# A change to a kernel

A Trainium2 kernel in raw Bass. Each change is traced through the code before it is run; then its result is given, and at the end why.

## The inputs

From the reference program:

~~~python
D_MODEL = 1024
BATCH = 1
SEQ = 256
DEPTH = 2
CTX_LEN = 256
GRID_W = 64
EPS = 1e-6
N_MOD = 9
D_FF = 2816
FNET_GROUPS = 4
FNET_GROUP_DIM = 128
FNET_DIM = FNET_GROUPS * FNET_GROUP_DIM
NA_HEADS = 8
NA_HEAD_DIM = 64
NA_DIM = NA_HEADS * NA_HEAD_DIM
NA_KH = 8
NA_KW = 16
AB_IN_DIM = FNET_DIM + 3 * NA_DIM
AB_OUT_DIM = FNET_DIM + NA_DIM
MLA_HEADS = 8
MLA_NOPE = 128
MLA_ROPE = 64
MLA_V = 128
MLA_Q_RANK = 384
MLA_KV_RANK = 128
MLA_IN_DIM = MLA_Q_RANK + MLA_KV_RANK + MLA_ROPE
ROPE_BASE = 10000.0
Q_BLOCK = 128
N_EVEN = (DEPTH + 1) // 2
N_ODD = DEPTH // 2
DEPTH_2 = 1
ATTN_GROUPS = ((128, 1), (512, 4), (2048, 16))
N_ATTN_GROUPS = 3
HEADS_PER_GROUP = 8
HEAD_DIM_A = 64
ATTN_GROUP_WIDTH = HEADS_PER_GROUP * HEAD_DIM_A
ATTN_QKV_WIDTH = N_ATTN_GROUPS * ATTN_GROUP_WIDTH
DN_HEADS = 8
DN_HEAD_DIM = 128
DN_WIDTH = DN_HEADS * DN_HEAD_DIM
CONV_WIDTH = 4
CHUNK = 64
N_EXPERT_GROUPS = 4
EXPERTS_PER_GROUP = 4
N_EXPERTS = N_EXPERT_GROUPS * EXPERTS_PER_GROUP
def setup_inputs(seed=0):
    out = dict(first_inputs(seed))
    for name, value in second_inputs(seed + 1).items():
        if name != "x":
            out[name + "_2"] = value
    return out
def setup_inputs(seed=0):
    import zlib
    import numpy as np
    out = dict(_drawn_inputs(seed))
    spreads = {}
    factors = {'norm_g': 3.672,
     'ab_rpb': 8.0,
     'mla_g_q': 8.0,
     'mla_g_kv': 8.0,
     'q_norm_2': 5.176,
     'k_norm_2': 8.0,
     'dn_out_norm_2': 2.88,
     'b_router_group_2': 5.364,
     'b_router_expert_2': 8.0,
     'norm_ple_2': 18.278}
    for name, (base, spread) in spreads.items():
        noise = np.random.default_rng([zlib.crc32(name.encode()), seed]).standard_normal(out[name].shape)
        drawn = base * np.exp(spread * noise) if base else spread * noise
        out[name] = __import__('jax').numpy.asarray(drawn.astype(out[name].dtype))
    for name, factor in factors.items():
        out[name] = (out[name] * factor).astype(out[name].dtype)
    return out
~~~

## The kernel

This version passes the check below. Parts that the changes do not touch are left out, as marked.

~~~python
from contextlib import ExitStack, contextmanager
import numpy as np
import concourse.bass as bass
from concourse import mybir
F32 = mybir.dt.float32
F32R = mybir.dt.float32r
ALU = mybir.AluOpType
ACT = mybir.ActivationFunctionType
AX = mybir.AxisListType
P = 128
D = 1024
KT = D // P
SEQ = 256
TOK = 2 * SEQ
QT = SEQ // P
# ... lines 16 to 20 left out
NEG = -1e30
# ... lines 22 to 46 left out
FIRST, COUNT, READS = {}, {}, {}
# ... lines 48 to 84 left out
def host_constants():
    i = np.arange(P)
    eye = np.eye(P)
    half = (i[:, None] // 64 == i[None, :] // 64).astype(float)
# ... lines 89 to 109 left out
    add = [np.where(o, 0.0, NEG) for o in ok]
# ... lines 111 to 113 left out
    up = np.where(i[None, :] >= i[:, None], 0.0, NEG)
# ... lines 115 to 129 left out
def chunk_maker(inputs):
# ... lines 131 to 139 left out
    def up(g, u):
# ... lines 141 to 181 left out
def host_inputs(inputs):
    f = {k: np.asarray(v) for k, v in inputs.items()}
    cols = lambda v: v.reshape(-1, P).T
# ... lines 185 to 199 left out
    bias = np.where(inside, f["ab_rpb"][0][:, ri, ci], np.float32(NEG))
    bias = bias.reshape(8, QT, P, SEQ).transpose(2, 0, 1, 3)
    tall = lambda w: w.reshape(KT, P, -1).transpose(1, 0, 2).reshape(P, -1)
    w_small = np.concatenate([tall(f["w_in_2"][0][:, 8704:8720]), tall(np.concatenate(
# ... lines 204 to 206 left out
    out.update(params=np.concatenate([params[n] for n, _ in PARAMS], 1), x_t=x, bias=bias,
               ple=feat(f["p_2"][0, 0]), w_small=w_small)
    return {k: np.ascontiguousarray(v) for k, v in out.items()}
PHASES = ["ada", "ffn0", "mixer_a", "ffn1", "ffn2", "mla", "ffn3", "final", "attn_b", "delta", "merge", "moe", "ple"]
def build_program(nc, dram, out, last_phase="ple"):
    ctx = ExitStack()
    phases = PHASES[:PHASES.index(last_phase) + 1]
    with ctx:
        def sb(name, shape, dt=F32):
            return ctx.enter_context(nc.sbuf_tensor(name, shape, dt))
        def sem(name):
            return ctx.enter_context(nc.semaphore(name))
        x = sb("x", [P, KT, TOK])
        raw = [sb(f"raw{s}", [P, UNIT]) for s in range(SLOTS)]
        whi = [sb(f"whi{s}", [P, UNIT], F32R) for s in range(SLOTS)]
        wlo = [sb(f"wlo{s}", [P, UNIT], F32R) for s in range(SLOTS)]
        H = KT * TOK
        A = FF_TILES * TOK
        h_at = nc.sbuf_base
        h_all = sb("h_all", [P, 2 * H], F32R)
        a_at = nc.sbuf_base
        a_all = sb("a_all", [P, 2 * A], F32R)
        assert h_at % 32 == 0 and a_at == h_at + 8 * H and nc.sbuf_base == a_at + 8 * A
        base = sb("base", [P, 3 * P])
        par = sb("par", [P, NPAR])
        gbuf = [sb(f"gbuf{j}", [P, TOK]) for j in range(2)]
        std = [sb(f"std{j}", [P, TOK]) for j in range(2)]
        sqb = gbuf
        small_hi, small_lo = sb("small_hi", [P, 288], F32R), sb("small_lo", [P, 288], F32R)
# ... lines 236 to 242 stand in the diff
        hwork = nc.alloc_sbuf_tensor_at("hwork", [P, 2 * H], F32, offset=h_at)
        def W(at, *shape):
            n = int(np.prod(shape))
            return view(work[:, at:at + n], shape)
        def R(at, *shape):
            n = int(np.prod(shape))
            return view(a_all[:, at:at + n], shape)
        def view(ap, shape):
            if len(shape) == 1:
                return ap
            if len(shape) == 2:
                return ap.rearrange("p (a b) -> p a b", a=shape[0])
            return ap.rearrange("p (a b c) -> p a b c", a=shape[0], b=shape[1])
        h_hi, h_lo = (view(h_all[:, j * H:(j + 1) * H], (KT, TOK)) for j in range(2))
# ... lines 257 to 263 left out
        lin = ctx.enter_context(nc.psum_tensor("lin", [P, 4, 512], F32))
# ... lines 265 to 268 left out
        units_done = sem("units_done")
        lin_read = [sem(f"lin_read{b}") for b in range(4)]
# ... lines 271 to 273 left out
        def S(name):
            if name not in made:
                made[name] = sem(name)
            return made[name]
        A_U, A_Q, A_K, A_V = (j * 2048 for j in range(4))
        A_DFT, A_BIAS, A_FV, A_P, A_PT, A_CAT = 8192, 9472, 13568, 14592, 15616, 16640
        M_CQ, M_CKV, M_KR, M_QR = 0, 768, 1280, 1792
        M_CQH, M_CQL, M_CKH, M_CKL = 2816, 3584, 4352, 4864
        M_KRR, M_QRR, M_QN, M_KN, M_V, M_P, M_PT, M_ROPE, M_O = (
            5376, 5888, 6912, 8960, 13056, 17152, 18176, 19200, 19840)
        B_QK, B_V, B_BANDS, B_P, B_PT, B_OA = 0, 6144, 9216, 10368, 11904, 13440
        OA_HI, OA_LO = 20480, 21504
        D_CV, D_Z, D_A, D_T, D_TT, D_Q1, D_AT, D_TMP = 0, 6144, 8192, 10240, 12288, 14336, 16384, 18432
        C_GATE, C_M, C_MH, C_ML, OB_HI, OB_LO = 10240, 14336, 16384, 18432, 0, 2048
        h_wide = view(hwork[:, 0:H], (KT, TOK))
        def delta_table(n):
            return h_wide[:, n // 2, SEQ + (n % 2) * P:SEQ + (n % 2 + 1) * P]
        def softmax_items(kind):
            items = []
            for h in range(8):
                half, t2 = slice(64 * (h % 2), 64 * (h % 2) + 64), h // 2
                for qt in range(QT):
                    q0 = qt * P
                    if kind == "window":
                        q, k, v = W(A_Q, 4, TOK), W(A_K, 4, TOK), W(A_V, 4, 512)
                        bias = W(A_BIAS, 8, QT * SEQ)[:, h, qt * SEQ:(qt + 1) * SEQ]
# ... lines 300 to 346 left out
        NORMS = {
            "ffn0": (0, TOK, "load"), "mixer_a": (1, TOK, "down0"), "ffn1": (2, TOK, "ab_out"),
            "ffn2": (3, TOK, "down1"), "mla": (4, TOK, "down2"), "ffn3": (5, SEQ, "mla_o"),
            "final": (6, SEQ, "down3"), "attn_b": (7, SEQ, "final"), "moe": (8, SEQ, "b_out"),
            "ple": (9, SEQ, "exp_down"),
        }
        def squares_of(phase):
            return W(4096, KT, TOK) if NORMS[phase][2] in ("ab_out", "mla_o", "b_out") else h_wide
        def norm_gain(phase, k, s):
            if phase in ("ffn0", "mixer_a", "ffn1", "ffn2", "mla", "ffn3"):
# ... lines 357 to 362 stand in the diff
            return 12 if stage.startswith("down") else 16 if stage == "exp_down" else 4
        def width(stage, j):
            return 6 * P if stage.startswith("down") and j % 3 == 2 else SIZES[stage]
        beta, alpha, minus_abs, soft, decay_rate, gate = (
            view(small[:, 32:48], (2, 8)), view(small[:, 48:64], (2, 8)), view(small[:, 64:80], (2, 8)),
            view(small[:, 80:96], (2, 8)), small[:, 96:104], view(small[:, 112:128], (2, 8)))
        cum, minus_cum, tail, grown, minus_grown = (
            view(small[:, 128:144], (2, 8)), view(small[:, 144:160], (2, 8)), small[:, 160:168],
            small[:, 168:176], small[:, 176:184])
        v_rows = view(hwork[:, H:2 * H], (KT, TOK))[:, :, SEQ:TOK]
# ... lines 373 to 379 left out
        def scalar_delta(act, group_norm):
            with act.Fori(0, 6) as i:
                for j in range(4):
                    act.wait_ge(lin_read[j], i + READS["b_conv"][j] + 1)
                    act.activation(wide(W(D_CV, 24, SEQ)[:, bass.ds(i * 4 + j, 1)]), gbuf[j % 2][:, 0:SEQ], ACT.Silu)\
                        .then_inc(S("conv_done"), 1)
            with act.Fori(0, 2) as i:
                for j in range(4):
                    act.wait_ge(units_done, i * 4 + FIRST["b_z"] + j + 1)
                    act.activation(wide(W(D_Z, 8, SEQ)[:, bass.ds(i * 4 + j, 1)]), lin[:, j, 0:SEQ], ACT.Silu)\
                        .then_inc(lin_read[j], 1)
# ... lines 391 to 410 left out
            for m in range(4 * LEVELS):
# ... lines 412 to 414 left out
                act.activation(W(D_Q1, 2, 512)[:, m % 2], lin[:, m % 2], ACT.Copy).then_inc(S("q1_read"), 1)
            act.wait_ge(S("delta_o_read"), 4)
            group_norm("delta_out")
        def vector_delta(dve, own, link, parts, begin, through, split, group_norm):
            def conv_turn(i, j):
# ... lines 420 to 425 left out
                dve.wait_ge(units_done, i * 4 + FIRST["b_conv"] + j + 1)
# ... lines 427 to 433 left out
                ins.then_inc(lin_read[j], 1)
# ... lines 435 to 450 left out
            dve.tensor_tensor(tail, pair[0][:, 1, 16:24], cum[:, 0], ALU.subtract).then_inc(S("cum_ready"), 1)
            dve.wait_ge(S("grown_ready"), 1)
            link(dve.scalar_tensor_tensor(minus_grown, grown, -1.0, beta[:, 1], ALU.mult, ALU.mult))
            for r in range(6):
                dve.wait_ge(S("turn_full"), r + 1)
                for c in range(4):
                    h, n = (2 * r + c // 2, c % 2) if r < 4 else (4 * (r - 4) + c, 0)
                    dst = v_rows[:, h, n * P:(n + 1) * P] if r < 4 else k_tail[:, h]
# ... lines 459 to 461 left out
            dve.wait_ge(S("delta_tables_in"), 16)
# ... lines 463 to 536 left out
        def vector_moe(dve, own, link):
# ... lines 538 to 540 left out
            dve.wait_ge(S("desc_in"), 16)
# ... lines 542 to 553 left out
            dve.tensor_tensor(r_exp, gl, b4(gmax), ALU.subtract).then_inc(S("router_step"), 1)
# ... lines 555 to 565 left out
            dve.tensor_tensor(e2, m2, m1, ALU.subtract).then_inc(S("router_step"), 1)
# ... lines 567 to 580 left out
        def load_unit(sp, stage, i, j):
# ... lines 582 to 587 left out
            elif FIRST[stage] < SPLIT0 or (isinstance(i, int) and u < SPLIT0 + SLOTS):
                sp.wait_ge(units_done, u - SLOTS + 1)
# ... lines 590 to 611 left out
        INNER = {"up0": 0, "up1": FF_TILES, "up2": 2 * FF_TILES, "up3": 3 * FF_TILES, "exp_up": 4 * FF_TILES}
        PHASE_STAGES = {
            "ada": ["ada"], "ffn0": ["up0", "down0"], "mixer_a": ["ab_uqk", "ab_v", "ab_out"],
            "ffn1": ["up1", "down1"], "ffn2": ["up2", "down2"],
            "mla": ["mla_in", "mla_uq", "mla_uk", "mla_uv", "mla_o"], "ffn3": ["up3", "down3"], "final": [],
            "attn_b": ["b_qk", "b_v"], "delta": ["b_conv", "b_z", ], "merge": ["b_gates", "branch_a", "branch_b", "b_out"],
            "moe": ["exp_up", "exp_down"], "ple": ["ple_gate", "ple_w"],
        }
        @block.sync
        def _(sp):
            for name, dst in (("params", par[:, :]), ("c_base", base[:, :])):
                sp.dma_start(dst, dram[name]).then_inc(S("params_in"), 16)
            sp.dma_start(x[:, :, :], dram["x_t"]).then_inc(S("x_in"), 16)
            for ph in phases:
                for stage in PHASE_STAGES[ph]:
# ... lines 627 to 650 stand in the diff
            item = [0]
            group = [0]
            squares = [0]
            def done_here(ins):
                act.wait_ge(act_own, own.inc(ins))
            def norm(ph):
                n, cols, src = NORMS[ph]
                for k in range(KT):
                    if src == "load":
# ... lines 660 to 683 stand in the diff
                    act.wait_ge(units_done, i * 4 + FIRST[stage] + j + 1)
                    act.activation(place(i * 4 + j), lin[:, b, 0:cols], func, scale=scale).then_inc(lin_read[b], 1)
                n = COUNT[stage] // 4
                if n > 1:
# ... lines 688 to 693 left out
            def ffn(stage, cols):
                with act.Fori(0, COUNT[stage] // 4) as i:
                    for j in range(2):
                        g = 2 * j
                        act.wait_ge(units_done, i * 4 + FIRST[stage] + g + 1)
                        act.wait_ge(inner_ready, i * 2 + INNER[stage] + j + 1)
                        act.activation(gbuf[j][:, 0:cols], lin[:, g, 0:cols], ACT.Silu).then_inc(lin_read[g], 1)
            def group_norm(kind):
                items = group_norms(kind)
                buf = {}
                def square(n):
                    for src in items[n][0]:
# ... lines 706 to 708 left out
                        act.activation(sqb[q % 2][:, 0:src.shape[1]], src, ACT.Square).then_inc(S("group_sq"), 1)
                        squares[0] += 1
                def root(n):
                    sources, _, inv, _ = items[n]
                    cols = sources[0].shape[1]
                    g = group[0]
                    act.wait_ge(S("group_summed"), buf[n])
# ... lines 716 to 722 stand in the diff
                for n in range(len(items) + 1):
                    if n < len(items):
                        square(n)
                        buf[n] = squares[0]
                    if n:
                        root(n - 1)
            def softmaxes(kind, p_at, pt_at, p_len):
                items = softmax_items(kind)
                N = len(items)
                for t in range(N + 1):
                    if t < N:
# ... lines 734 to 738 left out
                        act.activation(W(p_at, 2, p_len)[:, t % 2, 0:cols], pair[t % 2].rearrange("p a b -> p (a b)")[:, 0:cols],
                                       ACT.Exp, bias=small[:, 16 + n % 2:17 + n % 2], scale=scale,
                                       accum_out=small[:, 18 + n % 2:19 + n % 2]).then_inc(S("exp_ready"), 1)
                    if t:
# ... lines 743 to 746 left out
                        act.activation(W(pt_at, 2, p_len)[:, (t - 1) % 2, 0:cols],
                                       lin.rearrange("p a b -> p (a b)")[:, 0:cols], ACT.Copy)\
# ... lines 749 to 751 left out
            act.activation(cond[:, :, :], view(P_("cond"), (KT, 2)), ACT.Silu).then_inc(S("cond_ready"), 1)
            row = W(0, 2, 512)
            with act.Fori(0, 18) as i:
                for j in range(2):
                    act.wait_ge(units_done, i * 8 + 4 * j + 4)
                    act.wait_ge(S("ada_turned"), i * 2 + j + 1)
                    act.activation(row[0:2, j, :], lin[0:2, j, :], ACT.Copy).then_inc(lin_read[j], 1)
            for ph in phases:
# ... lines 760 to 763 left out
                if ph == "mixer_a":
                    copy_out("ab_uqk", TOK, lambda j: W(A_U, 12, TOK)[:, bass.ds(j, 1)].rearrange("p a t -> p (a t)"))
                    for b in range(4):
                        act.wait_ge(units_done, FIRST["ab_v"] + 4)
                        act.activation(W(A_V, 4, 512)[:, b], lin[:, b], ACT.Copy).then_inc(lin_read[b], 1)
# ... lines 769 to 775 left out
                if ph == "mla":
                    for j in range(5):
                        act.wait_ge(units_done, FIRST["mla_in"] + j + 1)
                        cols = SEQ if j < 3 else TOK
                        dst = W(M_CQ, 3, SEQ)[:, j] if j < 3 else W(M_CKV if j == 3 else M_KR, TOK)
                        act.activation(dst, lin[:, j % 4, 0:cols], ACT.Copy).then_inc(lin_read[j % 4], 1)
                    act.wait_ge(lin_read[0], READS["mla_in end"][0])
                    act.wait_ge(lin_read[3], READS["mla_in end"][3])
                    group_norm("mla")
                    for n in range(12):
                        act.wait_ge(units_done, FIRST["mla_uq"] + n // 2 + 1)
                        dst = W(M_QN, 8, SEQ)[:, n] if n < 8 else W(M_QR, 4, SEQ)[:, n - 8]
                        act.activation(dst, lin[:, n % 4, 0:SEQ], ACT.Copy).then_inc(lin_read[n % 4], 1)
                    for n in range(8):
                        act.wait_ge(units_done, FIRST["mla_uk"] + n // 4 + 1)
                        act.activation(W(M_KN, 8, TOK)[:, n], lin[:, n % 4], ACT.Copy).then_inc(lin_read[n % 4], 1)
                    for n in range(8):
                        act.wait_ge(units_done, FIRST["mla_uv"] + n // 4 + 1)
                        act.activation(W(M_V, 4, 1024)[:, n % 4, (n // 4) * 512:(n // 4 + 1) * 512], lin[:, n % 4],
                                       ACT.Copy).then_inc(lin_read[n % 4], 1)
                    softmaxes("mla", M_P, M_PT, 512)
                if ph == "attn_b":
                    copy_out("b_qk", SEQ, lambda j: W(B_QK, 24, SEQ)[:, bass.ds(j, 1)].rearrange("p a t -> p (a t)"))
                    for nb in range(3):
                        for tt in range(2):
                            b = 2 * (nb % 2) + tt
                            act.wait_ge(units_done, FIRST["b_v"] + 4 * nb + 4)
                            act.activation(W(B_V, QT, 1536)[:, tt, nb * 512:(nb + 1) * 512], lin[:, b], ACT.Copy)\
                                .then_inc(lin_read[b], 1)
# ... lines 805 to 819 left out
            act.dma_start(out, x[:, :, 0:out.shape[2]]).then_inc(S("out_done"), 16)
            act.wait_ge(S("out_done"), 16)
        @block.vector
        def _(dve):
            own = Tally(vec)
            item, group = [0], [0]
            def link(ins):
                dve.wait_ge(vec, own.inc(ins))
            def split(stage, i, j):
# ... lines 829 to 833 left out
                dve.wait_ge(units_done, u - SLOTS + 1)
# ... lines 835 to 862 left out
            def parts(hi, lo, src, sem_):
                link(dve.tensor_copy(hi, src))
                dve.tensor_tensor(lo, src, hi.bitcast(F32), ALU.subtract).then_inc(sem_, 1)
            def norm(ph):
# ... lines 867 to 892 stand in the diff
                experts = stage == "exp_up"
                dve.wait_ge(units_done, i * 4 + FIRST[stage] + j + 1)
                dve.wait_ge(lin_read[j - 1], i + READS[stage][j - 1] + 1)
                g = gbuf[p][:, 0:cols]
# ... lines 897 to 900 left out
                dve.tensor_tensor(g, g, lin[:, j, 0:cols], ALU.mult).then_inc(lin_read[j], 1)
                dve.wait_ge(lin_read[j], i + READS[stage][j] + 1)
                hi, lo = (e_hi, e_lo) if experts else (a_hi, a_lo)
                at = lambda v: (v[:, t, 0:cols] if isinstance(t, int)
                                else v[:, bass.ds(t, 1), 0:cols].rearrange("p a t -> p (a t)"))
                link(dve.tensor_copy(at(hi), g))
                dve.tensor_tensor(at(lo), g, at(hi).bitcast(F32), ALU.subtract).then_inc(inner_ready, 1)
            def ffn_up(stage, cols):
# ... lines 909 to 913 left out
                through(stage, expert_turn if stage == "exp_up" else ffn_turn)
            def add_to_x(stage, j_unit, d, b, nth, scale_of, cols):
                dve.wait_ge(units_done, j_unit + 1)
# ... lines 917 to 923 left out
                ins.then_inc(lin_read[b], 1)
# ... lines 925 to 955 left out
            def softmaxes(kind, p_at, p_len):
                items = softmax_items(kind)
                N = len(items)
                for t in range(N + 2):
                    if t < N:
# ... lines 961 to 965 left out
                        m = small[:, 16 + n % 2:17 + n % 2]
                        link(dve.tensor_reduce(m, pair[t % 2].rearrange("p a b -> p (a b)")[:, 0:cols], AX.X, ALU.max))
                        dve.tensor_scalar(m, m, -scale, None, ALU.mult).then_inc(S("max_ready"), 1)
                    if 1 <= t <= N:
                        n, cols = item[0] + t - 1, items[t - 1][1]
                        dve.wait_ge(S("exp_ready"), n + 1)
                        r = small[:, 20 + n % 2:21 + n % 2]
                        link(dve.reciprocal(r, small[:, 18 + n % 2:19 + n % 2]))
                        p = W(p_at, 2, p_len)[:, (t - 1) % 2, 0:cols]
                        dve.tensor_scalar(p, p, r, None, ALU.mult).then_inc(S("probs_ready"), 1)
                    if t >= 2:
                        n, (_, _, _, _, dst, rows) = item[0] + t - 2, items[t - 2]
                        dve.wait_ge(S("o_full"), n + 1)
# ... lines 979 to 984 stand in the diff
            dve.sem_inc(inner_ready, 2)
            dve.sem_inc(S("mods_copied"), 2)
            flat = mods.rearrange("p a b -> p (a b)")
            with dve.Fori(0, 18) as i:
# ... lines 989 to 993 left out
            link(dve.tensor_tensor(mods[:, :, :], mods[:, :, :], P_("ada_b").unsqueeze(2).broadcast_to([P, 144, 2]), ALU.add))
            for layer in range(2):
                for n, m in enumerate((1, 4, 7)):
                    r = layer * 72 + m * 8
                    g = P_("norm_g")[:, (layer * 3 + n) * 8:(layer * 3 + n) * 8 + 8].unsqueeze(2).broadcast_to([P, 8, 2])
                    link(dve.scalar_tensor_tensor(gains[:, layer * 3 + n], mods[:, r:r + 8, :], 1.0, g, ALU.add, ALU.mult))
                for m in (2, 8):
                    r = layer * 72 + m * 8
                    link(dve.tensor_scalar(mods[:, r:r + 8, :], mods[:, r:r + 8, :], 0.5, None, ALU.mult))
            for ph in phases:
                if ph.startswith("ffn"):
                    n = ph[3]
                    layer, m, cols = int(n) // 2, (2, 8)[int(n) % 2], TOK if ph != "ffn3" else SEQ
                    begin("up" + n)
                    norm(ph)
                    ffn_up("up" + n, cols)
                    begin("down" + n)
                    down("down" + n, cols, layer, m)
                if ph == "mixer_a":
# ... lines 1013 to 1018 left out
                    for b in range(4):
                        dve.wait_ge(lin_read[b], READS["ab_v end"][b])
# ... lines 1021 to 1032 left out
                if ph == "mla":
# ... lines 1034 to 1045 left out
                    dve.wait_ge(S("rope_in"), 16)
                    rope = W(M_ROPE, 640)
                    cos, sin = rope[:, P:P + SEQ], rope[:, P + SEQ:P + 2 * SEQ]
                    for b in range(4):
                        dve.wait_ge(lin_read[b], READS["mla_uq end"][b])
                    link(dve.tensor_copy(W(M_KRR, TOK)[:, SEQ:TOK], W(M_KR, TOK)[:, SEQ:TOK]))
                    for n in range(5):
                        src = W(M_QR, 4, SEQ)[:, n] if n < 4 else W(M_KR, TOK)[:, 0:SEQ]
                        dst = W(M_QRR, 4, SEQ)[:, n] if n < 4 else W(M_KRR, TOK)[:, 0:SEQ]
# ... lines 1055 to 1058 left out
                        dve.tensor_tensor(dst, dst, src, ALU.add).then_inc(S("rope_done"), 1)
# ... lines 1060 to 1066 left out
                if ph == "attn_b":
                    begin("b_qk")
                    norm(ph)
                    dve.wait_ge(S("w_small_in"), 16)
# ... lines 1071 to 1080 left out
                if ph == "merge":
# ... lines 1082 to 1084 left out
                    for b in range(4):
                        dve.wait_ge(lin_read[b], READS["b_gates end"][b])
                    for n in range(8):
# ... lines 1088 to 1091 left out
                        dve.wait_ge(units_done, FIRST["branch_a"] + n // 2 + 1)
                        dve.tensor_tensor(W(C_M, 8, SEQ)[:, n], lin[:, n % 4, 0:SEQ], W(C_GATE, 16, SEQ)[:, n], ALU.mult)\
                            .then_inc(lin_read[n % 4], 1)
                    for n in range(8):
                        if n + LOOK < 8:
                            split("branch_b", (n + LOOK) // 4, (n + LOOK) % 4)
                        dve.wait_ge(units_done, FIRST["branch_b"] + n + 1)
                        t = W(C_GATE, 16, SEQ)[:, 8 + n]
                        dve.tensor_tensor(t, lin[:, n % 4, 0:SEQ], t, ALU.mult).then_inc(lin_read[n % 4], 1)
                        dve.wait_ge(lin_read[n % 4], READS["branch_b"][n % 4] + n // 4 + 1)
                        m = W(C_M, 8, SEQ)[:, n]
                        link(dve.tensor_tensor(m, m, t, ALU.add))
                    begin("b_out")
                    parts(R(C_MH, 2048), R(C_ML, 2048), W(C_M, 2048), S("merged_ready"))
                    out_stage("b_out", SEQ)
                if ph == "moe":
                    begin("exp_up")
                    norm(ph)
                    vector_moe(dve, own, link)
                    ffn_up("exp_up", SEQ)
                    begin("exp_down")
                    down("exp_down", SEQ)
                if ph == "ple":
# ... lines 1115 to 1120 stand in the diff
                            split("ple_gate", (j + LOOK) // 4, (j + LOOK) % 4)
                    begin("ple_w")
                    for b in range(4):
                        dve.wait_ge(lin_read[b], READS["ple_gate end"][b])
                    for n in range(8):
                        dve.wait_ge(units_done, FIRST["ple_w"] + n // 4 + 1)
                        t = W(8192, 8, SEQ)[:, n]
                        dve.tensor_tensor(t, lin[:, n % 4, 0:SEQ], t, ALU.mult).then_inc(lin_read[n % 4], 1)
                        dve.wait_ge(lin_read[n % 4], READS["ple_w"][n % 4] + n // 4 + 1)
                        link(dve.tensor_tensor(x[:, n, 0:SEQ], x[:, n, 0:SEQ], t, ALU.add))
            link(dve.tensor_copy(small[:, 22:23], eps[:, :]))
            dve.sem_inc(S("x_final"), 1)
        @block.tensor
        def _(pe):
            item, group, squares = [0], [0], [0]
            def ready(stage, i, j):
                pe.wait_ge(weights_split, i * body(stage) + (FIRST[stage] + j - SPLIT0 + 1))
# ... lines 1138 to 1145 stand in the diff
                    ins = pe.matmul(out_, b, hi[n], start=False, stop=stop and n == len(cols) - 1)
                return ins
            def streamed(out_, slot, c0, c1, hi, lo, start, stop):
                a, b = whi[slot][:, c0:c1], wlo[slot][:, c0:c1]
                pe.matmul(out_, hi, a, start=start, stop=False)
                pe.matmul(out_, hi, b, start=False, stop=False)
                return pe.matmul(out_, lo, a, start=False, stop=stop)
            def norm(ph):
                n, cols, _ = NORMS[ph]
                for k in range(KT):
# ... lines 1156 to 1166 stand in the diff
                        for j in range(4):
                            one(i, j)
                else:
                    for i in range(n):
                        for j in range(4):
                            one(i, j)
                return n, rest
# ... lines 1174 to 1181 stand in the diff
                with pe.Fori(0, 2) as i:
                    for d in range(4):
                        bank_free(down_, d, i)
                        for j in range(per):
                            slot = ready(down_, i, d * per + j)
                            ks = list(range(8 * j, min(total, 8 * j + 8)))
                            if d == 0:
# ... lines 1189 to 1195 stand in the diff
                    g = group[0]
                    cols = sources[0].shape[1]
                    if g >= 2:
                        pe.wait_ge(S("group_std"), g - 1)
# ... lines 1200 to 1206 left out
            def softmaxes(kind, p_at, pt_at, p_len):
                items = softmax_items(kind)
                N = len(items)
                for t in range(N + 2):
                    if t < N:
# ... lines 1212 to 1217 left out
                        for q, (a, b, lhs, rhs) in enumerate(ops):
                            new = a // 512 not in seen
                            seen.add(a // 512)
# ... lines 1221 to 1257 left out
            with pe.Fori(0, 18) as i:
                for j in range(2):
                    bank_free("ada", j, i)
                    for q in range(4):
                        u = 4 * j + q
                        pe.wait_ge(raw_loaded[q], (i * 2 + j + 1) * 16)
                        for kk in range(2):
                            ins = pe.matmul(lin[0:2, j, :], cond[:, 2 * q + kk, :], raw[q][:, kk * 512:(kk + 1) * 512],
                                            start=q + kk == 0, stop=q + kk == 4)
                        ins.then_inc(units_done, 1)
                for j in range(2):
                    pe.wait_ge(lin_read[j], i + READS["ada"][j] + 1)
# ... lines 1270 to 1274 left out
            for ph in phases:
                if ph in NORMS:
                    norm(ph)
                if ph.startswith("ffn"):
# ... lines 1279 to 1286 stand in the diff
                            if j == 0:
                                bank_free("ab_v", tt, 0)
                            for kk in range(2):
                                k = 2 * j + kk
                                t = slice(tt * P, (tt + 1) * P)
                                ins = streamed(lin[:, tt], slot, kk * 512, kk * 512 + 512, h_hi[:, k, t], h_lo[:, k, t],
                                               k == 0, k == KT - 1)
                        ins.then_inc(units_done, 1)
                    for b in range(4):
                        pe.wait_ge(lin_read[b], READS["ab_v end"][b])
                    pe.wait_ge(S("dft_in"), 16)
                    dft = W(A_DFT, 1280)
# ... lines 1299 to 1320 left out
                    pe.wait_ge(S("bias_in"), 16)
                    pe.wait_ge(S("na_q_ready"), 1)
                    pe.wait_ge(S("dft_outer_read"), 8)
                    softmaxes("window", A_P, A_PT, 512)
                    softmaxes("context", A_P, A_PT, 512)
# ... lines 1326 to 1337 stand in the diff
                    cq = [[R(at, 3, SEQ)[:, k] for k in range(3)] for at in (M_CQH, M_CQL)]
                    for j in range(6):
                        slot = ready("mla_uq", 0, j)
                        for half in range(2):
                            n = 2 * j + half
                            bank_free("mla_uq", n % 4, n // 4)
                            ins = stationary(lin[:, n % 4, 0:SEQ], slot, range(3 * half, 3 * half + 3), cq[0], cq[1], True, True)
                        ins.then_inc(units_done, 1)
                    ck = [R(at, TOK) for at in (M_CKH, M_CKL)]
                    for n in range(8):
                        if n % 4 == 0:
                            slot = ready("mla_uk", 0, n // 4)
                        bank_free("mla_uk", n % 4, n // 4)
                        ins = stationary(lin[:, n % 4], slot, [n % 4], [ck[0]], [ck[1]], True, True)
                        if n % 4 == 3:
                            ins.then_inc(units_done, 1)
                    for n in range(8):
                        if n % 4 == 0:
                            slot = ready("mla_uv", 0, n // 4)
                        bank_free("mla_uv", n % 4, n // 4)
                        t = slice((n % 4) * P, (n % 4 + 1) * P)
                        ins = streamed(lin[:, n % 4], slot, 0, 512, ck[0][:, t], ck[1][:, t], True, True)
                        if n % 4 == 3:
                            ins.then_inc(units_done, 1)
                    pe.wait_ge(S("rope_in"), 16)
                    for b in range(4):
                        pe.wait_ge(lin_read[b], READS["mla_uv end"][b])
                    for n in range(5):
# ... lines 1366 to 1368 left out
                        pe.matmul(pair[0][:, n % 2, 0:SEQ], W(M_ROPE, 640)[:, 0:P], src, start=True, stop=True)\
                            .then_inc(S("rotated"), 1)
                    pe.wait_ge(S("rope_done"), 5)
                    softmaxes("mla", M_P, M_PT, 512)
# ... lines 1373 to 1380 stand in the diff
                            for tt in range(QT):
                                b = 2 * (nb % 2) + tt
                                if j == 0:
                                    bank_free("b_v", b, nb // 2)
                                for kk in range(2):
                                    k = 2 * j + kk
                                    t = slice(tt * P, (tt + 1) * P)
                                    ins = streamed(lin[:, b], slot, kk * 512, kk * 512 + 512, h_hi[:, k, t], h_lo[:, k, t],
                                                   k == 0, k == KT - 1)
                            ins.then_inc(units_done, 1)
                    group_norm("qk")
                    pe.wait_ge(S("group_done"), 14)
                    pe.wait_ge(S("bands_in"), 16)
                    for b in range(4):
                        pe.wait_ge(lin_read[b], READS["b_v end"][b])
                    softmaxes("banded", B_P, B_PT, 768)
                if ph == "delta":
                    pe.wait_ge(S("oa_ready"), 1)
                    panels("b_conv", tiles(h_hi, SEQ), tiles(h_lo, SEQ))
                    panels("b_z", tiles(h_hi, SEQ), tiles(h_lo, SEQ))
# ... lines 1401 to 1404 left out
                    pe.wait_ge(S("delta_tables_in"), 16)
# ... lines 1406 to 1461 left out
                    for s_ in range(8):
# ... lines 1463 to 1465 left out
                        for c in range(4):
# ... lines 1467 to 1469 left out
                            ins = pe.matmul(lin[:, 2 * (step % 2) + hb, c * P:(c + 1) * P], lhs, rhs, start=True, stop=True)
# ... lines 1471 to 1481 left out
                if ph == "merge":
                    panels("b_gates", tiles(h_hi, SEQ), tiles(h_lo, SEQ))
                    for n in range(8):
                        if n % 2 == 0:
                            slot = ready("branch_a", 0, n // 2)
                        bank_free("branch_a", n % 4, n // 4)
                        oa = [[R(at, 4, SEQ)[:, k] for k in range(4)] for at in (OA_HI, OA_LO)]
                        ins = stationary(lin[:, n % 4, 0:SEQ], slot, range(4 * (n % 2), 4 * (n % 2) + 4), oa[0], oa[1], True, True)
                        if n % 2:
                            ins.then_inc(units_done, 1)
                    pe.wait_ge(S("ob_ready"), 1)
                    panels("branch_b", tiles(R(OB_HI, 8, SEQ), SEQ), tiles(R(OB_LO, 8, SEQ), SEQ))
# ... lines 1494 to 1500 stand in the diff
                        if j >= 2:
                            pe.wait_ge(S("comb_read"), j - 1)
                        for e in (2 * j, 2 * j + 1):
                            for tt in range(QT):
                                at = (e % 2) * SEQ + tt * P
                                ins = pe.matmul(pair[1][:, j % 2, at:at + P], combine[:, tt, e:e + 1].to_broadcast([P, P]), ident,
                                                start=True, stop=True)
# ... lines 1508 to 1515 stand in the diff
                        if n % 4 == 0:
                            slot = ready("ple_w", 0, n // 4)
                        bank_free("ple_w", n % 4, n // 4)
                        ins = stationary(lin[:, n % 4, 0:SEQ], slot, range(2 * (n % 4), 2 * (n % 4) + 2), pl[0], pl[1], True, True)
                        if n % 4 == 3:
                            ins.then_inc(units_done, 1)
    return nc
def kernel(**inputs):
# ... lines 1524 to 1527 left out
    dram = {n: nc.dram_tensor(n, a.shape, mybir.dt.from_np(a.dtype), kind="ExternalInput").ap() for n, a in arrays.items()}
    out = nc.dram_tensor("out", (P, KT, SEQ), F32, kind="ExternalOutput").ap()
    build_program(nc, dram, out)
# ... lines 1531 to 1533 left out
~~~

## The check

Each version is built for the chip and then run in the instruction-level simulator with its race detector on. The run must end, and the outputs must be finite and agree with the reference within bounds. A version can fail by a data race, a semaphore race, a deadlock, NaN or inf, wrong values, a read of memory that it has not written, or a refusal by the build. The simulator fills memory that was never written with NaN and refuses most reads of bytes that still belong to an earlier tile. The race detector takes semaphore waits and drains, with what follows from them, as order. Queue order serves between TensorE's matmuls and transposes, except in the row-tile case below; on another engine it does not order a compute instruction's write after an earlier compute instruction's read, whatever the distance. It also counts as data races, when nothing orders them, two engines on one PSUM bank and 32-partition quadrant, reads included; two matmuls from different row tiles of one tiling mode into one bank and quadrant; and two Pool instructions in which different Q7 cores both read or both write the same 16 partitions, the cores being counted from each operand's start partition. A wait on an engine's compute instruction covers its earlier compute instructions. Most reads of SBUF or PSUM bytes last written under another tensor's name are refused, padding included.

## Change 1, to the kernel above

~~~diff
--- before.py
+++ after.py
@@ -236,7 +236,7 @@
         mods = sb("mods", [P, 2 * N_MOD * KT, 2])
         gains = sb("gains", [P, 6, KT, 2])
         cond = sb("cond", [P, KT, 2])
-        eps = sb("eps", [P, 1])
+        eps, zero = sb("eps", [P, 1]), sb("zero", [P, 1])
         small = sb("small", [P, 512])
         ident, ones, half_ones = base[:, 0:P], base[:, P:2 * P], base[:, 2 * P:3 * P]
         work = nc.alloc_sbuf_tensor_at("work", [P, 2 * A], F32, offset=a_at)
@@ -357,6 +357,8 @@
                 return gains[:, NORMS[phase][0], k, s:s + 1]
             name = {"final": "final_g", "attn_b": "norm_mix", "moe": "norm_ffn", "ple": "norm_ple"}[phase]
             return P_(name)[:, k:k + 1]
+        def norm_shift(n, k, s):
+            return mod(n // 3, (0, 3, 6)[n % 3], k, s) if n < 6 else zero[:, :]
         def mod(layer, m, k, s):
             return mods[:, layer * 72 + m * 8 + k, s:s + 1]
         def body(stage):
@@ -627,24 +629,25 @@
                     load_stage(sp, stage)
         @block.gpsimd
         def _(pool):
-            if "mixer_a" in phases:
-                pool.wait_ge(lin_read[3], READS["down0 end"][3])
-                pool.dma_start(W(A_DFT, 1280), dram["c_dft"]).then_inc(S("dft_in"), 16)
-                pool.dma_start(W(A_BIAS, 4096), dram["bias"].rearrange("p a b c -> p (a b c)")).then_inc(S("bias_in"), 16)
-            if "mla" in phases:
-                pool.wait_ge(lin_read[3], READS["down2 end"][3])
-                pool.dma_start(W(M_ROPE, 640), dram["c_rope"]).then_inc(S("rope_in"), 16)
-            if "attn_b" in phases:
-                pool.wait_ge(lin_read[3], READS["down3 end"][3])
-                pool.dma_start(W(B_BANDS, 1152), dram["c_bands"]).then_inc(S("bands_in"), 16)
-                pool.dma_start(W(OA_HI, 288), dram["w_small"]).then_inc(S("w_small_in"), 16)
-                pool.wait_ge(S("h_ready"), 2 * 7 + 1)
-                pool.dma_start(h_wide[:, 0:5, SEQ:TOK], dram["c_delta"].rearrange("p (a b) -> p a b", a=5))\
-                    .then_inc(S("delta_tables_in"), 16)
-                pool.dma_start(small[:, 0:4], dram["c_desc"]).then_inc(S("desc_in"), 16)
-            if "ple" in phases:
-                pool.wait_ge(lin_read[3], READS["exp_down end"][3])
-                pool.dma_start(W(20480, QT, SEQ), dram["ple"]).then_inc(S("ple_in"), 16)
+            for ph in phases:
+                if ph == "mixer_a":
+                    pool.wait_ge(lin_read[3], READS["down0 end"][3])
+                    pool.dma_start(W(A_DFT, 1280), dram["c_dft"]).then_inc(S("dft_in"), 16)
+                    pool.dma_start(W(A_BIAS, 4096), dram["bias"].rearrange("p a b c -> p (a b c)")).then_inc(S("bias_in"), 16)
+                if ph == "mla":
+                    pool.wait_ge(lin_read[3], READS["down2 end"][3])
+                    pool.dma_start(W(M_ROPE, 640), dram["c_rope"]).then_inc(S("rope_in"), 16)
+                if ph == "attn_b":
+                    pool.wait_ge(lin_read[3], READS["down3 end"][3])
+                    pool.dma_start(W(B_BANDS, 1152), dram["c_bands"]).then_inc(S("bands_in"), 16)
+                    pool.dma_start(W(OA_HI, 288), dram["w_small"]).then_inc(S("w_small_in"), 16)
+                    pool.dma_start(small[:, 0:4], dram["c_desc"]).then_inc(S("desc_in"), 16)
+                    pool.wait_ge(S("h_ready"), 8 * 7 + 1)
+                    pool.dma_start(h_wide[:, 0:5, SEQ:TOK], dram["c_delta"].rearrange("p (a b) -> p a b", a=5))\
+                        .then_inc(S("delta_tables_in"), 16)
+                if ph == "ple":
+                    pool.wait_ge(lin_read[3], READS["exp_down end"][3])
+                    pool.dma_start(W(20480, QT, SEQ), dram["ple"]).then_inc(S("ple_in"), 16)
         @block.scalar
         def _(act):
             own = Tally(act_own)
@@ -660,24 +663,20 @@
                         if k == 0:
                             act.wait_ge(S("x_in"), 16)
                     elif src == "final":
-                        if k % 4 == 0:
-                            act.wait_ge(S("h_ready"), 2 * 6 + k // 4 + 1)
+                        act.wait_ge(S("h_ready"), 8 * 6 + k + 1)
                     else:
                         act.wait_ge(lin_read[k % 4], READS[src][k % 4] + k // 4 + 1)
                     act.activation(squares_of(ph)[:, k, 0:cols], x[:, k, 0:cols], ACT.Square).then_inc(S("sq_ready"), 1)
                 act.wait_ge(S("sums_done"), n + 1)
                 act.activation(std[0][:, 0:cols], norm_bank[:, 0:cols], ACT.Sqrt, scale=1 / D, bias=eps[:, :])\
                     .then_inc(S("std_ready"), 1)
-                if n < 6:
-                    layer, m = n // 3, (0, 3, 6)[n % 3]
-                    for k in range(KT):
-                        if k % 4 == 0:
-                            act.wait_ge(S("h_scaled"), 2 * n + k // 4 + 1)
-                        for s in range(cols // SEQ):
-                            v = W(0, KT, TOK)[:, k, s * SEQ:(s + 1) * SEQ]
-                            ins = act.activation(v, v, ACT.Identity, bias=mod(layer, m, k, s))
-                        if k % 4 == 3:
-                            ins.then_inc(S("h_shifted"), 1)
+                for k in range(KT if ph != "final" else 0):
+                    act.wait_ge(S("h_scaled"), 8 * n + k + 1 - (8 if n > 6 else 0))
+                    for s in range(cols // SEQ):
+                        t = slice(s * SEQ, (s + 1) * SEQ)
+                        ins = act.activation(h_hi[:, k, t], W(0, KT, TOK)[:, k, t], ACT.Identity,
+                                             bias=norm_shift(n, k, s))
+                    ins.then_inc(S("h_hi_ready"), 1)
             def copy_out(stage, cols, place, func=ACT.Copy, scale=1.0, wait=None):
                 def one(i, j):
                     b = j % 4
@@ -716,7 +715,7 @@
                     if g >= 2:
                         act.wait_ge(S("group_done"), g - 1)
                     else:
-                        act.wait_ge(S("h_ready"), 2 * NORMS["mla"][0] + 2)
+                        act.wait_ge(S("h_ready"), 8 * NORMS["mla"][0] + 8)
                     act.activation(std[g % 2][:, 0:cols], pair[1][:, g % 2, 0:cols], ACT.Sqrt, scale=inv, bias=eps[:, :])\
                         .then_inc(S("group_std"), 1)
                     group[0] += 1
@@ -867,26 +866,22 @@
                 n, cols, _ = NORMS[ph]
                 dve.wait_ge(S("std_ready"), n + 1)
                 link(dve.reciprocal(std[1][:, 0:cols], std[0][:, 0:cols]))
-                for half in range(2):
-                    for k in range(4 * half, 4 * half + 4):
+                for t in range(KT + 2 if ph != "final" else KT):
+                    if t < KT:
                         for s in range(cols // SEQ):
-                            t = slice(s * SEQ, (s + 1) * SEQ)
-                            dst = x[:, k, t] if ph == "final" else W(0, KT, TOK)[:, k, t]
-                            ins = dve.scalar_tensor_tensor(dst, x[:, k, t], norm_gain(ph, k, s), std[1][:, t],
+                            c = slice(s * SEQ, (s + 1) * SEQ)
+                            dst = x[:, t, c] if ph == "final" else W(0, KT, TOK)[:, t, c]
+                            ins = dve.scalar_tensor_tensor(dst, x[:, t, c], norm_gain(ph, t, s), std[1][:, c],
                                                            ALU.mult, ALU.mult)
-                    if ph == "final":
+                        ins.then_inc(S("h_ready" if ph == "final" else "h_scaled"), 1)
+                    if t >= 2 and ph != "final":
+                        k = t - 2
+                        dve.wait_ge(S("h_hi_ready"), 8 * n + k + 1 - (8 if n > 6 else 0))
+                        for s in range(cols // SEQ):
+                            c = slice(s * SEQ, (s + 1) * SEQ)
+                            ins = dve.scalar_tensor_tensor(h_lo[:, k, c], W(0, KT, TOK)[:, k, c], norm_shift(n, k, s),
+                                                           h_hi[:, k, c].bitcast(F32), ALU.add, ALU.subtract)
                         ins.then_inc(S("h_ready"), 1)
-                    elif n < 6:
-                        ins.then_inc(S("h_scaled"), 1)
-                    else:
-                        link(ins)
-                if ph == "final":
-                    return
-                for half in range(2):
-                    k = slice(4 * half, 4 * half + 4)
-                    if n < 6:
-                        dve.wait_ge(S("h_shifted"), 2 * n + half + 1)
-                    parts(h_hi[:, k, 0:cols], h_lo[:, k, 0:cols], W(0, KT, TOK)[:, k, 0:cols], S("h_ready"))
             def inner(stage, cols, i, j):
                 p = j // 2
                 t = i * 2 + p
@@ -979,6 +974,7 @@
                         dve.tensor_copy(dst, lin[rows, 2 + (t - 2) % 2, 0:P]).then_inc(S("o_read"), 1)
                 item[0] += N
                 dve.wait_ge(S("o_read"), item[0])
+            dve.memset(zero[:, :], 0.0)
             link(dve.memset(eps[:, :], EPS))
             for b in range(4):
                 dve.sem_inc(lin_read[b], 1)
@@ -1115,6 +1111,7 @@
                     begin("ple_gate")
                     norm(ph)
                     dve.wait_ge(S("ple_in"), 16)
+                    dve.wait_ge(S("h_ready"), 8 * NORMS[ph][0] + 8)
                     parts(R(0, 512), R(512, 512), W(20480, 512), S("ple_split"))
                     for j in range(8):
                         if j + LOOK < 8:
@@ -1138,8 +1135,10 @@
                 return (FIRST[stage] + j) % SLOTS
             def bank_free(stage, b, nth):
                 pe.wait_ge(lin_read[b], nth + READS[stage][b])
-            def stationary(out_, slot, cols, hi, lo, start, stop):
+            def stationary(out_, slot, cols, hi, lo, start, stop, norm_of=None):
                 for n, c in enumerate(cols):
+                    if norm_of:
+                        pe.wait_ge(S("h_ready"), 8 * NORMS[norm_of][0] + n + 1)
                     a, b = whi[slot][:, c * P:(c + 1) * P], wlo[slot][:, c * P:(c + 1) * P]
                     pe.matmul(out_, a, hi[n], start=start and n == 0, stop=False)
                     pe.matmul(out_, a, lo[n], start=False, stop=False)
@@ -1156,11 +1155,12 @@
                     pe.wait_ge(S("sq_ready"), n * KT + k + 1)
                     ins = pe.matmul(norm_bank[:, 0:cols], ones, squares_of(ph)[:, k, 0:cols], start=k == 0, stop=k == KT - 1)
                 ins.then_inc(S("sums_done"), 1)
-            def panels(stage, hi, lo):
+            def panels(stage, hi, lo, norm_of=None):
                 def one(i, j):
                     slot = ready(stage, i, j)
                     bank_free(stage, j % 4, i)
-                    stationary(lin[:, j % 4, 0:hi[0].shape[1]], slot, range(KT), hi, lo, True, True).then_inc(units_done, 1)
+                    stationary(lin[:, j % 4, 0:hi[0].shape[1]], slot, range(KT), hi, lo, True, True,
+                               norm_of if j == 0 else None).then_inc(units_done, 1)
                 n, rest = divmod(COUNT[stage], 4)
                 if n > 1:
                     with pe.Fori(0, n) as i:
@@ -1174,8 +1174,7 @@
             def tiles(v, cols):
                 return [v[:, k, 0:cols] for k in range(KT)]
             def ffn(up, down_, cols):
-                pe.wait_ge(S("h_ready"), H_READY[up])
-                panels(up, tiles(h_hi, cols), tiles(h_lo, cols))
+                panels(up, tiles(h_hi, cols), tiles(h_lo, cols), NORM_OF[up])
                 hi, lo = (e_hi, e_lo) if up == "exp_up" else (a_hi, a_lo)
                 total = EXP_TILES if up == "exp_up" else FF_TILES
                 per = COUNT[down_] // KT
@@ -1189,7 +1188,7 @@
                                 pe.wait_ge(inner_ready, INNER[up] + ks[-1] + 1 + 2)
                             stationary(lin[:, d, 0:cols], slot, range(len(ks)), [hi[:, k, 0:cols] for k in ks],
                                        [lo[:, k, 0:cols] for k in ks], j == 0, j == per - 1).then_inc(units_done, 1)
-            H_READY = {"up0": 2, "up1": 6, "up2": 8, "up3": 12, "exp_up": 18}
+            NORM_OF = {"up0": "ffn0", "up1": "ffn1", "up2": "ffn2", "up3": "ffn3", "exp_up": "moe"}
             def group_norm(kind):
                 items = group_norms(kind)
                 for sources, mat, _, _ in items:
@@ -1279,8 +1278,7 @@
                     n = ph[3]
                     ffn("up" + n, "down" + n, SEQ if n == "3" else TOK)
                 if ph == "mixer_a":
-                    pe.wait_ge(S("h_ready"), 4)
-                    panels("ab_uqk", tiles(h_hi, TOK), tiles(h_lo, TOK))
+                    panels("ab_uqk", tiles(h_hi, TOK), tiles(h_lo, TOK), ph)
                     for j in range(4):
                         slot = ready("ab_v", 0, j)
                         for tt in range(4):
@@ -1326,12 +1324,12 @@
                     pe.wait_ge(S("cat_ready"), 2)
                     panels("ab_out", tiles(h_hi, TOK), tiles(h_lo, TOK))
                 if ph == "mla":
-                    pe.wait_ge(S("h_ready"), 10)
                     for j in range(5):
                         cols = SEQ if j < 3 else TOK
                         slot = ready("mla_in", 0, j)
                         bank_free("mla_in", j % 4, j // 4)
-                        stationary(lin[:, j % 4, 0:cols], slot, range(KT), tiles(h_hi, cols), tiles(h_lo, cols), True, True)\
+                        stationary(lin[:, j % 4, 0:cols], slot, range(KT), tiles(h_hi, cols), tiles(h_lo, cols), True, True,
+                                   ph if j == 0 else None)\
                             .then_inc(units_done, 1)
                     group_norm("mla")
                     pe.wait_ge(S("latents_ready"), 2)
@@ -1373,8 +1371,7 @@
                     pe.wait_ge(S("cat_ready"), 4)
                     panels("mla_o", tiles(h_hi, SEQ), tiles(h_lo, SEQ))
                 if ph == "attn_b":
-                    pe.wait_ge(S("h_ready"), 16)
-                    panels("b_qk", tiles(h_hi, SEQ), tiles(h_lo, SEQ))
+                    panels("b_qk", tiles(h_hi, SEQ), tiles(h_lo, SEQ), ph)
                     for nb in range(3):
                         for j in range(4):
                             slot = ready("b_v", 0, 4 * nb + j)
@@ -1494,7 +1491,7 @@
                     pe.wait_ge(S("merged_ready"), 1)
                     panels("b_out", tiles(R(C_MH, 8, SEQ), SEQ), tiles(R(C_ML, 8, SEQ), SEQ))
                 if ph == "moe":
-                    pe.wait_ge(S("h_ready"), 18)
+                    pe.wait_ge(S("h_ready"), 8 * NORMS[ph][0] + 8)
                     small_product(pair[0][:, 0], 8 * 16, 20, S("logits_full"))
                     pe.wait_ge(S("combine_ready"), 1)
                     for j in range(8):
@@ -1508,8 +1505,7 @@
                         ins.then_inc(S("comb_full"), 1)
                     ffn("exp_up", "exp_down", SEQ)
                 if ph == "ple":
-                    pe.wait_ge(S("h_ready"), 20)
-                    panels("ple_gate", tiles(h_hi, SEQ), tiles(h_lo, SEQ))
+                    panels("ple_gate", tiles(h_hi, SEQ), tiles(h_lo, SEQ), ph)
                     pe.wait_ge(S("ple_split"), 1)
                     pl = [[R(at, 2, SEQ)[:, k] for k in range(2)] for at in (0, 512)]
                     for n in range(8):
~~~

### Trace

1. Hunks in order.
- `zero` [P,1] is allocated beside `eps`.
- `norm_shift(n, k, s)` returns a `mod` column for n < 6, else `zero`.
- Pool DMAs move into a phase loop. The `c_desc` DMA now precedes the `h_ready` wait, whose threshold is `8 * 7 + 1`.
- ACT norm: the final-source wait is `8 * 6 + k + 1`. ACT now writes `h_hi` from `W(0)` per k and increments `h_hi_ready`, which replaces `h_shifted`.
- ACT group root: threshold `8 * NORMS["mla"][0] + 8`.
- DVE norm: a skewed loop of KT+2 trips, with per-k `h_scaled`, `h_hi_ready` and `h_ready`. It writes `h_lo`.
- DVE: `memset(zero)`, and an extra `h_ready` wait in ple.
- PE: `stationary`, `panels`, `ffn`, mixer_a, mla, attn_b, moe and ple take per-k or full `h_ready` waits.

2. `zero`. It adds 4 bytes a partition, allocated after the `h_at`/`a_at` assertion, so that alignment is untouched. The writer is `dve.memset(zero[:, :], 0.0)`. The following `link(dve.memset(eps...))` waits on a later DVE instruction, which covers the memset for DVE's own pointer reads. ACT first reads `zero` at n=7 after waiting `h_scaled` 49, a later DVE increment. Closed.

3. Semaphore totals. `h_ready`: each norm n gives 8, final included through `"h_ready" if ph == "final"`. After n=5 it is 48, after final 56, after attn_b 64, moe 72, ple 80. `h_scaled` and `h_hi_ready` skip final: 48 after n=5, and for n=7, k=0 the wait is 56+0+1-8 = 49, the first new increment. For n=9, k=7 it is 72+8-8 = 72 = 9 norms × 8. All agree. DVE alone increments `h_ready` and `h_scaled`, ACT alone `h_hi_ready`, so no two engines' increments can be confused.

4. Can the skewed loop lock? Trip t=0 writes `W[:,0]`, `h_scaled` 1; t=1 gives 2; t=2 gives 3 and then waits `h_hi_ready` 1, which ACT gives after `h_scaled` 1. Middle t=5 waits for k=3, needing `h_scaled` 4, with 6 present. Trips 8 and 9 only wait for k=6 and 7, with all eight scaled. ACT waits on nothing from the `h_lo` half. No cycle. In final, `range(KT if ph != "final" else 0)` and the DVE guard both skip.

5. Is `W[:,k]` read safely by DVE after DVE wrote it? The skill's VectorE page denies that the pipeline drain protects a same-engine read after write. The wait `h_hi_ready` 8n+k+1 follows ACT's `h_scaled` wait, which follows DVE's own write of both s halves, since the increment sits on the last. The order is transitive and closed. `h_hi[:,k]` is likewise ordered before its read by DVE.

6. Arithmetic of the low part: `scalar_tensor_tensor(h_lo, W, shift, h_hi.bitcast(F32), ALU.add, ALU.subtract)` gives (W+shift)-h_hi. The high part is ACT Identity of W plus the same shift, stored as F32R. Even if the two engines differ in the last bit, the low part restores W+shift. The output dtype is the one `tensor_copy` had; SBUF writes by ACT and DVE are legal. All operands start at partition 0, so the different-quadrant condition does not arise.

7. ACT writing `h_hi`, which aliases `hwork` squares. For n=0 the squares are `h_wide[:,k]`, exactly the `h_hi` bytes. ACT waits `sums_done` n+1, given on PE's last sum matmul, before the Sqrt and thus before any `h_hi` write. For ffn1, ffn3 and moe the squares sit in `W(4096...)`, while PE could still read `h_hi` in `ab_out` or `mla_o`. ACT's square waits cover lin reads of the source stage, and `sums_done` follows these matmuls on PE. `h_lo` writes follow `h_hi_ready`. The written extent is `cols`, the same extent that PE and the `bitcast` read, so no byte is read under another name.

8. `W(0...)` reuse after the norm. ACT copies into `W(A_U...)`, `W(M_CQ)`, `W(B_QK)`, and DVE writes `a_hi`, all in W's first 4096 elements. In each case the first `units_done` comes from unit j=0. There `stationary` loops n=0..7 and waits up to 8·index+8. For mla: 33..40; for attn_b: 57..64. So the first unit proves every `h_lo` read of W complete, and through `h_hi_ready` every ACT read. In `Fori` the same constant wait passes on later trips. Later j follow j=0 on PE.

9. Does PE see both s halves? The `h_ready` increment is on the last s of k, and a wait covers earlier DVE instructions. For up0, trip i=0, k=0: threshold 1 covers `h_lo[:,0,0:512]`, and `h_hi[:,0]` through DVE's own wait. `mla_in` j=0 reads SEQ columns and j=3 reads TOK; the full 40 has been reached. `ab_v` comes after `ab_uqk`. Closed.

10. ple: does `parts(R(0, 512), R(512, 512), ...)` overwrite W bytes that DVE has just read in the last `h_lo`? It overlaps k=0 and k=1 of W. The new `dve.wait_ge(S("h_ready"), 8 * NORMS[ph][0] + 8)` waits 80, which is the last `h_lo` completion. Closed.

11. moe: `small_product` waits 72 = 64+8, and no low tile is missing. `exp_up` gets `NORM_OF` "moe", already satisfied. `vector_moe` lines are partly left out; its printed start waits `desc_in`.

12. Pool. The order of DMAs over mixer_a, mla, attn_b and ple follows PHASES as before. `c_desc` writes `small[:, 0:4]` once `lin_read[3]` reaches down3 end. Printed users of `small` begin at column 16, and moe waits `desc_in`. Delta tables write `h_wide[:, 0:5, SEQ:TOK]` at `h_ready` 57, while ACT and DVE may still write k=1..7. Those touch only `0:SEQ`, as cols = SEQ in attn_b. The last TOK-wide readers, in mla, are far behind. Disjoint.

13. `std`. ACT may write `std[g % 2]` in mla's group norm after 40, which follows all scaled reads of `std[1]`. DVE's next `reciprocal` into `std[1]` after final waits `std_ready` 8. That needs squares k=0..7, hence `h_ready` 56, the last reader's increment. Closed.

14. PE start: dropping the early `h_ready` wait exposes `ready` and `bank_free` first. `begin` precedes DVE's `norm`, and neither needs the norm's end, so no cycle. PE writes to lin banks stay behind `bank_free`.

15. Weighing: the riskiest new access is DVE's `h_lo` read of `W` and ACT-written `h_hi`, closed by `dve.wait_ge(S("h_hi_ready"), 8 * n + k + 1 - (8 if n > 6 else 0))`. Next comes ple's overwrite, closed by the 80 wait. No printed fault remains; residual risk lies in omitted lines. The forecast is a pass.

Verdict before the run: it passes the check (chance of passing: 86 in 100).

### Result

The version passed the check.

## Why change 1 passed

A near version deadlocked:

~~~text
DeadlockException: Deadlock detected!
simulate(): machine quiescent with 48 timeline(s) still parked — deadlock:
  core 0 I-11056: parked on SemWait { wait: SyncWait { sync_type: semaphore, id: 126, ant_name: Some("sq_ready"), wait_mode: sem_ge_imm, wait_value: Some(60), wait_reg: None }, receive_overhead_ns: 29 }
  core 0 I-14145: parked on SemWait { wait: SyncWait { sync_type: semaphore, id: 104, ant_name: Some("weights_split"), wait_mode: sem_ge_reg, wait_value: None, wait_reg: Some("SP_tmp_994") }, receive_overhead_ns: 0 }
[cut]
~~~

From that version to this one:

~~~diff
--- before.py
+++ after.py
@@ -643,10 +643,10 @@
                     pool.dma_start(W(OA_HI, 288), dram["w_small"]).then_inc(S("w_small_in"), 16)
                     pool.dma_start(small[:, 0:4], dram["c_desc"]).then_inc(S("desc_in"), 16)
+                    pool.wait_ge(S("h_ready"), 8 * 7 + 1)
+                    pool.dma_start(h_wide[:, 0:5, SEQ:TOK], dram["c_delta"].rearrange("p (a b) -> p a b", a=5))\
+                        .then_inc(S("delta_tables_in"), 16)
                 if ph == "ple":
                     pool.wait_ge(lin_read[3], READS["exp_down end"][3])
                     pool.dma_start(W(20480, QT, SEQ), dram["ple"]).then_inc(S("ple_in"), 16)
-                    pool.wait_ge(S("h_ready"), 8 * 7 + 1)
-                    pool.dma_start(h_wide[:, 0:5, SEQ:TOK], dram["c_delta"].rearrange("p (a b) -> p a b", a=5))\
-                        .then_inc(S("delta_tables_in"), 16)
         @block.scalar
         def _(act):
@@ -875,5 +875,5 @@
                                                            ALU.mult, ALU.mult)
                         ins.then_inc(S("h_ready" if ph == "final" else "h_scaled"), 1)
-                    if t >= 2:
+                    if t >= 2 and ph != "final":
                         k = t - 2
                         dve.wait_ge(S("h_hi_ready"), 8 * n + k + 1 - (8 if n > 6 else 0))
~~~

The easiest place to break is "final". It normalises x in place, and ACT gives no `h_hi_ready` there, since its loop runs over `range(KT if ph != "final" else 0)`. `if t >= 2 and ph != "final":` keeps DVE from waiting for it.

The near version had `if t >= 2:`. In "final" (n = 6) DVE gives `h_ready` 49, 50 and 51 for t = 0, 1, 2. It then waits for `h_hi_ready` 49, while six earlier norms gave only 48. ACT's square for k = 3 in "attn_b" waits for `h_ready` 8*6 + 3 + 1 = 52. PE waits for `sq_ready` 7*8 + 3 + 1 = 60. The message shows that 60. The parked `weights_split` wait uses the register `SP_tmp_994`, so it is likely SP, starved by the stopped DVE.

The Pool lines also differ. With the `c_delta` DMA queued behind `exp_down end`, the delta phase would wait for `delta_tables_in` while Pool waited for a later phase: a second cycle, not run alone. Here the DMA stands under "attn_b".

For the data, `h_hi_ready` orders ACT's high part before DVE's low part, and `h_ready` orders both before PE. These rules come from the code's waits and the check's race rule.

On a chip. No chip run of this version is shown, and a pass in the simulator leaves that open.

The trace in hindsight. The forecast was right. Step 4 decided it: "In final, `range(KT if ph != "final" else 0)` and the DVE guard both skip"; step 3's counts back it. Step 8 is false in "all in W's first 4096 elements": the `A_U` copies cover 12 × 512 = 6144 elements and the `B_QK` copies 24 × 256 = 6144. Only the norm's W region is 4096, and the first unit's waits still protect it. Step 12 stated that the Pool order follows PHASES, but did not ask what would happen if `c_delta` queued behind a later phase. Step 14 rests on the left-out body of `begin`, step 11 partly on left-out lines of `vector_moe`. The result settles those doubts for the simulator only.

To carry over. When a shared loop gains a wait on another engine's per-tile semaphore, check each phase in which that engine skips the increment, and check that no in-order DMA queue puts a needed transfer behind a wait for a later phase.
